# A change to a kernel

A Trainium2 kernel in raw Bass. Each change is traced through the code before it is run; then its result is given, and at the end why.

## The inputs

From the reference program:

~~~python
D_MODEL = 2048
BATCH = 1
SEQ = 256
DEPTH = 1
ATTN_WIDTH = D_MODEL // 2
HEAD_DIM_ATTN = 128
N_HEADS_ATTN = ATTN_WIDTH // HEAD_DIM_ATTN
DILATION_PATTERNS = ((128, 1), (512, 4), (2048, 16))
RET_WIDTH = D_MODEL // 2
N_HEADS_RET = 4
RET_V_DIM = RET_WIDTH // N_HEADS_RET
RET_QK_DIM = RET_V_DIM // 2
RET_CHUNK = 128
MIX_WIDTH = ATTN_WIDTH + RET_WIDTH
IN_SPLIT_SIZES = (ATTN_WIDTH, ATTN_WIDTH, ATTN_WIDTH, ATTN_WIDTH,
                  N_HEADS_RET * RET_QK_DIM, N_HEADS_RET * RET_QK_DIM, RET_WIDTH, RET_WIDTH)
IN_PROJ_WIDTH = sum(IN_SPLIT_SIZES)
IN_SPLIT_IDX = tuple(int(i) for i in np.cumsum(IN_SPLIT_SIZES)[:-1])
NORM_EPS = 1e-6
MASK_VALUE = -1e30
DEPTH_2 = 2
N_A = DEPTH_2 // 2
N_B = DEPTH_2 - N_A
A_QK_DIM = 128
A_V_DIM = 2 * A_QK_DIM
A_HEADS = D_MODEL // A_V_DIM
A_WIDTH = A_HEADS * A_V_DIM
B_HEAD_DIM = 128
B_HEADS = D_MODEL // B_HEAD_DIM
B_WIDTH = B_HEADS * B_HEAD_DIM
BLOCK = 128
NEG = -1e30
EPS = 1e-5
_drawn_inputs = setup_inputs
def setup_inputs(seed=0):
    out = dict(first_inputs(seed))
    for name, value in second_inputs(seed + 1).items():
        if name != "x":
            out[name + "_2"] = value
    return out
def setup_inputs(seed=0):
    import zlib
    import numpy as np
    out = dict(_drawn_inputs(seed))
    spreads = {}
    factors = {'norm_gain': 8.0,
     'b_ada': 3.62,
     'final_gain': 2.694,
     'b_mod_2': 5.839,
     'a_lam_k2_2': 8.0,
     'a_subln_g_2': 8.0,
     'kv_b_mod_2': 8.0}
    for name, (base, spread) in spreads.items():
        noise = np.random.default_rng([zlib.crc32(name.encode()), seed]).standard_normal(out[name].shape)
        drawn = base * np.exp(spread * noise) if base else spread * noise
        out[name] = __import__('jax').numpy.asarray(drawn.astype(out[name].dtype))
    for name, factor in factors.items():
        out[name] = (out[name] * factor).astype(out[name].dtype)
    return out
~~~

## The kernel

This version passes the check below. Parts that the changes do not touch are left out, as marked.

~~~python
import math
from contextlib import ExitStack
import numpy as np
import concourse.bass as bass
from concourse import mybir
F32 = mybir.dt.float32
F32R = mybir.dt.float32r
ALU = mybir.AluOpType
ACT = mybir.ActivationFunctionType
P = 128
D = 2048
SEQ = 256
TT = SEQ // P
KT = D // P
CHUNK = 512
STEP_KT = 2
STEPS = KT // STEP_KT
# ... lines 18 to 24 stand in the diff
RET_HEADS = 4
DIFF_HEADS = 8
FOX_HEADS = 16
HEAD = 128
# ... lines 29 to 45 left out
STEP_AT = [{h: s for s, h in enumerate(STEP_HALVES)}] + 2 * [{2 * s: s for s in range(1, 19)}]
# ... lines 47 to 95 left out
WEIGHT_CHUNKS = sum(n for _, _, n, _ in WEIGHT_RUNS)
# ... lines 97 to 106 left out
def gemv_steps(pair):
    n = PAIR_TILES.get(pair, 0)
    first = HEAD_TILES + sum(k for p, k in PAIR_TILES.items() if p < pair)
    if pair == 4:
        return [(h, first + i) for i, h in enumerate((0, 1, 3, 4, 6, 9, 10))]
    begin, end = {3: (0, 16), 5: (0, 15), 8: (1, 9), 18: (1, 9), 22: (0, 7), 9: (6, 16), 19: (5, 16)}.get(pair, (1, 14))
    return [(begin + i * ((end - begin) / n), first + i) for i in range(n)]
def evac_at(pair):
    return 4 * (pair - sum(p < pair for p in UNIT_PAIRS))
def units_before(pair):
    return UNITS_OF_PAIR * sum(p < pair for p in UNIT_PAIRS)
# ... lines 118 to 123 left out
def rounds_at(pair, h):
# ... lines 125 to 127 left out
    if pair in TURN_ENDS and h == TURN_END_AT:
        return [(TURN_ENDS[pair], r) for r in range(GATED_ROUNDS, TURNS)]
# ... lines 130 to 195 left out
def two_blocks(nc, a, out):
# ... lines 197 to 217 left out
    HEAD_ROOTS = {key: n for n, key in enumerate(k for k in ROOTS if k[0] == "head")}
    ROOTS = {key: n for n, key in enumerate(ROOTS)}
    with ExitStack() as ctx:
# ... lines 221 to 224 left out
        def sem(name):
            return ctx.enter_context(nc.semaphore(name))
        resid = sb("resid", [P, TT, D])
        act_parts = sb("act_parts", [P, KT, 2, SEQ], F32R)
        act_hi, act_lo = act_parts[:, :, 0], act_parts[:, :, 1]
        with nc.sbuf_tensor("late_hi", [P, COVER - LEAD, STEP_KT, CHUNK], F32R) as late_hi, \
                nc.sbuf_tensor("rest_of_q_and_k", [P, (2 * TT - 1) * D], F32), \
                nc.sbuf_tensor("early_hi", [P, LEAD, STEP_KT, CHUNK], F32R) as early_hi:
            pass
        area = sb("area", [P, 3, TT, D])
        Q, K, V = 0, 1, 2
        heads = area[:].rearrange("p w t (u n) -> p w (t u) n", n=SEQ)
        w_hi = sb("w_hi", [P, LEAD, STEP_KT, CHUNK], F32R)
        with nc.sbuf_tensor("raw", [P, SLOTS, STEP_KT, CHUNK], F32) as raw:
            pass
        w_lo = sb("w_lo", [P, SLOTS, STEP_KT, CHUNK], F32R)
        gw = sb("gw", [P, GEMV_RING, D])
        c_act = sb("c_act", [P, D])
# ... lines 243 to 275 left out
        side = sb("side", [P, 2, CHUNK])
        banks = [psum(f"bank{i}", [P, CHUNK]) for i in range(8)]
        acc_banks, t_bank, s_banks, o_bank = banks[0:4], banks[4], banks[5:7], banks[7]
        ident_landed = sem("ident_landed")
        vecs_landed = sem("vecs_landed")
        c_landed = [sem(f"c_landed{i}") for i in range(2)]
        decays_landed = sem("decays_landed")
# ... lines 283 to 291 stand in the diff
        hi_ready = sem("hi_ready")
        lo_ready = sem("lo_ready")
        half_used = sem("half_used")
# ... lines 295 to 302 left out
        head_kept = sem("head_kept")
# ... lines 304 to 310 left out
        gemv_used = sem("gemv_used")
# ... lines 312 to 324 left out
        unit_kept = sem("unit_kept")
        dve_chain = sem("dve_chain")
        consts_ready = sem("consts_ready")
# ... lines 328 to 333 stand in the diff
        sigmoid_to_dve = sem("sigmoid_to_dve")
        lam_products = sem("lam_products")
        lam_exped = sem("lam_exped")
# ... lines 337 to 351 left out
        def spare(n):
            return probs[:, n % 3 * CHUNK:(n % 3 + 1) * CHUNK]
# ... lines 354 to 359 left out
            if isinstance(value, int) and value <= 0:
                return
            eng.wait_ge(s, value)
# ... lines 363 to 368 stand in the diff
            return decay_table(h + 1) if h + 1 < RET_HEADS else side[:, 1]
        def q_cols(layer, u):
            if is_ret(layer, u):
                return 1024 + (u - DIL_HEADS) * WIDE
            return u * HEAD
        def k_src(layer, u, tt):
            if is_ret(layer, u):
                c = q_cols(layer, u) + HEAD
                return area[:, Q, tt, c:c + HEAD]
            return area[:, K, tt, u * HEAD:(u + 1) * HEAD]
# ... lines 379 to 387 left out
            return probs[:, s * w:(s + 1) * w]
        def blocks(layer):
            return ((0, 256), (256, 512)) if layer == 0 else ((0, 128), (128, 384))
# ... lines 391 to 406 stand in the diff
        def part(q, tt):
            if q in (6, 7):
                return area[:, K, tt, 1024 + (q - 6) * CHUNK:1024 + (q - 5) * CHUNK]
            which, col = (V, 1024 + (q - 8) * CHUNK) if q >= 8 else (q // 2, q % 2 * CHUNK)
            return area[:, which, tt, col:col + CHUNK]
        def part_scale(q):
            return QK_SCALE if q in (0, 1, 7) else 1.0
        def turn_bank(m, r):
            return banks[4 + r % TURN_BANKS]
        def row_places(layer):
            return area[:, K, 1], area[:, Q, 1]
        def y_place(layer):
            return V if layer else Q
# ... lines 420 to 432 left out
        MOD_SRC = ([(a["t_ada"], D * i) for i in range(3)] + [(a["t_mod0"], D * i) for i in range(3)]
                   + [(a["t_kv_mod"], D * i) for i in range(2)] + [(a["t_mod1"], D * i) for i in range(3)])
        DECAY_LOADS, DECAY_LOADS_AT, BIAS_LOADS_AT = 4, 60, 56
        gate_rows = nc.dram_tensor("gate_rows", (3, D), F32, kind="Internal").ap()
        forget_sums = nc.dram_tensor("forget_sums", (FOX_HEADS, 384), F32, kind="Internal").ap()
# ... lines 438 to 446 stand in the diff
                            (side[:, 0], a["t_fwd"]), (side[:, 1], a["t_bwd"]))[n]
                sp.dma_start(dst, src).then_inc(decays_landed, 16)
            def load_step(row, j):
                sp.dma_start(raw[:, j % SLOTS].rearrange("p k n -> p (k n)"), w_steps[bass.ds(row, P), :]
# ... lines 451 to 457 stand in the diff
                load_step(k * P, k)
                if k == DECAY_LOADS_AT:
                    sp.wait_ge(head_lo, KT)
                if 0 <= k - DECAY_LOADS_AT < DECAY_LOADS:
                    decay_load(k - DECAY_LOADS_AT)
                if 0 <= k - BIAS_LOADS_AT < 2:
                    i = k - BIAS_LOADS_AT
                    sp.dma_start(bias[:, i], a["t_dil"][i]).then_inc(bias_first, 16)
            with sp.Fori(0, WEIGHT_CHUNKS) as i:
                for j in range(STEPS):
                    k = FRONT_STEPS + j
                    sp.wait_ge(half_used, i * STEPS + (k - SLOTS + 1))
                    load_step(i * (STEPS * P) + k * P, j)
            for n in range(2 * TT):
                tt, cols = n // 2, slice(n % 2 * D // 2, (n % 2 + 1) * D // 2)
                sp.wait_ge(resid_ready, 2 * TT + n + 1)
                sp.dma_start(out[0, tt * P:(tt + 1) * P, cols], resid[:, tt, cols]).then_inc(stored, 16)
            sp.wait_ge(stored, 16 * 2 * TT)
        @block.gpsimd
        def _(pool):
# ... lines 478 to 485 stand in the diff
                b, k = mod_at(g)
                src, row = MOD_SRC[b]
                pool.dma_start(dst, src[row + k * P:row + (k + 1) * P].rearrange("p (t n) -> p t n", t=TT)
                               ).then_inc(landed, 16)
                if b - 1 in GATES and k == GEMV_RING - 1:
# ... lines 491 to 495 left out
            def inverse_root(key):
# ... lines 497 to 503 left out
                elif key[0] == "x":
                    pool.wait_ge(consts_ready, 1)
                    pool.wait_ge(x_squared, TT)
                    nc.gpsimd.tensor_scalar(mean_sq[:], square_sums[:], 1.0 / D, NORM_EPS,
# ... lines 508 to 523 left out
            def loads_after(pair):
                steps = gemv_steps(pair)
                for h in range(PAIR_STEPS):
                    if steps_of(pair, h):
                        layer, s = steps_of(pair, h)
                        if root_at(layer, s) is not None:
                            inverse_root(("head", layer, root_at(layer, s)))
                    for i, (at, g) in enumerate(steps):
                        if h <= at < h + 1 and g + GEMV_RING < MODS * KT:
                            if pair in NORM_PAIR and i == max(len(steps) - GEMV_RING, 0):
                                inverse_root(("norm", NORM_PAIR.index(pair), 0))
                                pool.wait_ge(raw_landed[LEAD - 1], 16 * (2 * pair + 3))
                            load(g + GEMV_RING)
                    if steps_of(pair, h):
                        layer, s = steps_of(pair, h)
                        if layer == 2 and 2 <= s + 1 < UNITS[2]:
                            mask_row(s + 1)
# ... lines 541 to 551 stand in the diff
                loads_after(p)
                if p == max(PAIR_TILES):
                    store_gate(2)
                if p in NORM_PAIR:
                    inverse_root(("norm", NORM_PAIR.index(p), 1))
                if p == PAIRS - 1:
                    for tt in range(TT):
                        inverse_root(("norm", 2, tt))
# ... lines 560 to 576 stand in the diff
                        held = in_bank_before(n, q, later)
                        if held and held[1]:
                            pe.wait_ge(evacuated, 2 * (CLOSED[1].index(held[0]) + 1))
# ... lines 580 to 582 left out
                for i, (q, kt) in enumerate(FRONT[n]):
# ... lines 584 to 588 left out
                    for tt in range(TT):
                        dst = banks[2 * bank_of(q, later) + tt][:]
                        hi = act_hi[:, kt, tt * P:(tt + 1) * P]
                        lo = act_lo[:, kt, tt * P:(tt + 1) * P]
                        nc.tensor.matmul(dst, hi, w_hi[:, n % LEAD, i], start=(kt == first), stop=False)
                        nc.tensor.matmul(dst, hi, w_lo[:, n % SLOTS, i], start=False, stop=False)
                        last = nc.tensor.matmul(dst, lo, w_hi[:, n % LEAD, i], start=False, stop=(kt == stop - 1))
                last.then_inc(half_used, 1)
            def turn_round(m, src, r):
                wait(pe, turned_lo, TURNS * (m - 1) + (r - TURN_BANKS + 1 if r >= TURN_BANKS else 0))
# ... lines 599 to 616 left out
            def unit_half(p, h):
# ... lines 618 to 625 left out
                for k in range(UNIT_KT):
                    kt = UNIT_KT * a + k
                    cols = slice(k * P, (k + 1) * P)
                    if kt == 0:
                        nc.tensor.matmul(bank[:], hi[:, cols], act_parts[:, kt].rearrange("p b t -> p (b t)"),
                                         start=True, stop=False)
                    last = nc.tensor.matmul(bank[:, 0:SEQ], lo[:, cols], act_hi[:, kt], start=False, stop=False)
                    if kt:
                        last = nc.tensor.matmul(bank[:], hi[:, cols], act_parts[:, kt].rearrange("p b t -> p (b t)"),
# ... lines 635 to 641 left out
            def tile_products(c, j, k, tt, w=None):
                kt = STEP_KT * j + k
                w = w_hi[:, j % LEAD] if w is None else w
                dst = acc_banks[2 * c + tt][:]
                hi = act_hi[:, kt, tt * P:(tt + 1) * P]
                lo = act_lo[:, kt, tt * P:(tt + 1) * P]
                nc.tensor.matmul(dst, hi, w[:, k], start=(kt == 0), stop=False)
                nc.tensor.matmul(dst, hi, w_lo[:, j % SLOTS, k], start=False, stop=False)
                return nc.tensor.matmul(dst, lo, w[:, k], start=False, stop=(kt == KT - 1))
# ... lines 651 to 686 left out
            def tile_round(m, i):
                tt, q = TILE_ROUNDS[i]
                wait(pe, turned_lo, TURNS * (m - 1) + (i - TURN_BANKS + 1 if i >= TURN_BANKS else 0))
                for k in range(4):
                    kt = 4 * q + k
                    last = nc.tensor.transpose(turn_bank(m, i)[:, k * P:(k + 1) * P],
                                               resid[:, tt, kt * P:(kt + 1) * P], ident[:])
                last.then_inc(turned, 1)
            def normed_pair(m, layer):
                p = TURN_PAIR[m]
                done = TURNS * (m - 1)
# ... lines 698 to 733 left out
                for h in range(COVER, PAIR_STEPS):
                    if h < STEPS:
                        pe.wait_ge(turned_hi, done + TURNS)
                        pe.wait_ge(turned_lo, done + TURNS)
                    half(p, h)
            def turn_rounds(p, h):
                for m, r in rounds_at(p, h):
                    layer = {1: 0, 3: 1, 6: 2}.get(m)
                    if layer is None:
# ... lines 743 to 745 left out
                        turn_round(m, resid, r)
# ... lines 747 to 751 left out
                    pe.wait_ge(gated, 8 * layer + TT * (2 * r * P // CHUNK + 1))
                    turn_round(m, area[:, y_place(layer)], r)
            def begun_pair(p):
                m = TURN_PAIR.index(p)
                for h in range(PAIR_STEPS):
                    if p in UNIT_PAIRS and h in (0, 2):
                        pe.wait_ge(turned_hi, TURNS * (m - 1) + (h + 2) * TURNS // 4)
                        pe.wait_ge(turned_lo, TURNS * (m - 1) + (h + 2) * TURNS // 4)
                    elif p not in UNIT_PAIRS and h < STEPS:
                        pe.wait_ge(turned_hi, TURNS * (m - 1) + h + 1)
                        pe.wait_ge(turned_lo, TURNS * (m - 1) + h + 1)
# ... lines 763 to 782 left out
            def scores_step(layer, s):
                units, u0 = UNITS[layer], UNIT0[layer]
                if layer == 0 and s < units:
# ... lines 786 to 789 left out
                    for tt in range(TT):
                        nc.tensor.transpose(t_bank[:, tt * P:(tt + 1) * P], area[:, Q, tt, c:c + HEAD], ident[:])
# ... lines 792 to 795 left out
                if 0 <= s - 1 < units:
# ... lines 797 to 800 left out
                    else:
                        pe.wait_ge(unit_kept, FIRST_Q_UNIT[layer] + u + 1)
                        q, k = heads[:, Q, u], heads[:, K, u]
# ... lines 804 to 809 left out
                    else:
                        for tt, (c0, c1) in enumerate(blocks(layer)):
# ... lines 812 to 814 left out
            def values_step(layer, s):
                units, u0, o0 = UNITS[layer], UNIT0[layer], OUT0[layer]
                if has_probs(layer, s - 2):
# ... lines 818 to 824 left out
                    for tt, (c0, c1) in enumerate(blocks(layer)):
# ... lines 826 to 830 left out
                if 0 <= s - 3 < units and out_of(layer, s - 3) is not None:
# ... lines 832 to 845 left out
                    for tt in range(TT):
                        keys = TT if layer == 0 else tt + 1
                        for j in range(keys):
                            at = j * SEQ + tt * P if layer == 0 else (tt if j == 0 else 2) * P
                            last = nc.tensor.matmul(o_bank[:, tt * w:(tt + 1) * w], pt[:, at:at + P],
                                                    area[:, V, j, c:c + w], start=(j == 0), stop=(j == keys - 1))
                    last.then_inc(weighed, 1)
            def forget_scores():
                pe.wait_ge(forget_split, 2)
                pe.wait_ge(t_free, T[("forget_rows",)])
                dst = t_bank[0:FOX_HEADS, 0:SEQ]
                for kt in range(KT):
                    nc.tensor.matmul(dst, wf_hi[:, kt], act_hi[:, kt], start=(kt == 0), stop=False)
                    nc.tensor.matmul(dst, wf_lo[:, kt], act_hi[:, kt], start=False, stop=False)
                    last = nc.tensor.matmul(dst, wf_hi[:, kt], act_lo[:, kt], start=False, stop=(kt == KT - 1))
                last.then_inc(t_ready, 1)
            def forget_turn():
                pe.wait_ge(forget_copied, 1)
                pe.wait_ge(t_free, T[("forget",)])
                for tt in range(TT):
                    last = nc.tensor.transpose(t_bank[:, tt * FOX_HEADS:(tt + 1) * FOX_HEADS],
                                               side[0:FOX_HEADS, 0, tt * P:(tt + 1) * P],
# ... lines 868 to 903 left out
            attention_pair(25)
            attention_pair(26)
            begun_pair(27)
# ... lines 907 to 913 stand in the diff
                act.wait_ge(raw_landed[j % SLOTS], landed)
                wait(act, half_used, half + (1 - LEAD))
                nc.scalar.copy(w_hi[:, b], raw[:, j % SLOTS]).then_inc(hi_ready, 1)
# ... lines 917 to 920 left out
            def decay_powers(n):
# ... lines 922 to 925 left out
                nc.scalar.activation(decay_table(n), side[:, 0], ACT.Exp, scale=decay[:, n:n + 1])
                nc.scalar.activation(decay_other(n), side[:, 1], ACT.Exp,
# ... lines 928 to 934 left out
            def silu_gate(layer):
                def copy_out(i, p0, c):
                    if p0 == GATE_PAIR[0]:
                        act.wait_ge(decay_used, RET_HEADS)
                    for tt in range(TT):
                        wait(act, gated, i * 4 + (8 * layer + 4 * (p0 - GATE_PAIR[layer]) + 2 * c + tt - 1))
                        nc.scalar.activation(side[:, tt], acc_banks[2 * c + tt][:], ACT.Silu).then_inc(evacuated, 1)
                return copy_out
            def split_early(p, h):
                act.wait_ge(raw_landed[h], 16 * (2 * p + 1))
                nc.scalar.copy(early_hi[:, h], raw[:, h]).then_inc(hi_ready, 1)
            def split_late(p, n):
                act.wait_ge(raw_landed[COVER + n], 16 * (2 * p + 2))
                nc.scalar.copy(late_hi[:, n], raw[:, COVER + n]).then_inc(hi_ready, 1)
            def square_chunk(n):
                act.wait_ge(summed, TT * (n + 1))
                for tt in range(TT):
                    wait(act, chunk_squared, TT * n + tt)
                    nc.scalar.activation(probs_t[:, 0], resid[:, tt, n * CHUNK:(n + 1) * CHUNK], ACT.Square,
                                         accum_out=chunk_squares[:, tt, n:n + 1]).then_inc(chunk_squared, 1)
            def tile_round(m, n, i, shift):
                tt, q = TILE_ROUNDS[i]
                layer = n - 1
                if i in BY_HALVES:
                    for n2 in range(2):
                        act.wait_ge(tile_shifted, 2 * (len(BY_HALVES) * layer + BY_HALVES.index(i)) + n2 + 1)
                        kt = 4 * q + 2 * n2
                        nc.scalar.copy(act_hi[:, kt:kt + 2, tt * P:(tt + 1) * P],
                                       side[:, tt, n2 * SEQ:(n2 + 1) * SEQ].rearrange("p (k t) -> p k t", k=2)
                                       ).then_inc(turned_hi if n2 else first_hi, 1)
                    return
                act.wait_ge(turned, TURNS * (m - 1) + i + 1)
                act_at = BY_ACT.index(i)
                if act_at >= 3:
                    act.wait_ge(turned_lo, TURNS * (m - 1) + BY_ACT[act_at - 3] + 1)
# ... lines 970 to 979 left out
            def turn_tiles(m, n, shift):
                act.wait_ge(scales_ready, n)
                def split(j):
                    k = PAIR_STEPS * TURN_PAIR[m] + j
                    act.wait_ge(raw_landed[j], 16 * (k // SLOTS + 1))
# ... lines 985 to 1000 left out
            def last_pair(p):
                for h in range(STEPS - LEAD):
                    chunk_halves(0, 2, 2 * p, [h + LEAD])
                for j in range(STEPS):
                    act.wait_ge(raw_landed[j], 16 * (2 * p + 2))
# ... lines 1006 to 1066 left out
            def plain_round(m, r):
                act.wait_ge(turned, TURNS * (m - 1) + r + 1)
                nc.scalar.copy(act_hi[:, 2 * r:2 * r + 2], banks[4 + r % TURN_BANKS][:].rearrange(
                    "p (k t) -> p k t", k=2)).then_inc(turned_hi, 1)
            def turn_round(m, n, r, shift):
                act.wait_ge(turned, TURNS * (m - 1) + r + 1)
# ... lines 1073 to 1078 left out
            def gate_rows_of(layer):
                act.wait_ge(weighed, OUT0[layer] + OUTS[layer])
                act.wait_ge(gate_stored, 16 * (layer + 1))
                act.dma_start(area[:, K, 0], row_of(gate_rows[layer])).then_inc(gate_landed, 16)
            def norm_rows(layer):
                gain, shift = row_places(layer)
                act.wait_ge(weighed, OUT0[layer] + OUTS[layer])
                act.dma_start(gain, row_of(a["final_gain"] if layer == 0 else a["ln_g_2"][layer - 1])
                              ).then_inc(rows_landed, 16)
                if layer:
                    act.dma_start(shift, row_of(a["ln_b_2"][layer - 1])).then_inc(rows_landed, 16)
# ... lines 1090 to 1096 left out
            def exp_step(layer, s):
                units, u0, o0 = UNITS[layer], UNIT0[layer], OUT0[layer]
                if 0 <= s - 1 < units and not is_ret(layer, s - 1):
# ... lines 1100 to 1106 left out
                    for tt, (c0, c1) in enumerate(blocks(layer)):
# ... lines 1108 to 1140 left out
            def load_row(u):
                act.wait_ge(forget_stored, 32)
                act.dma_start(forget_bias(u), row_of(forget_sums[u])).then_inc(row_landed[u % 2], 16)
            def sigmoid_exp(n, cols):
                act.wait_ge(sigmoid_to_act, 2 * n + 1)
                nc.scalar.activation(ls[:, 2, 0:cols], ls[:, 1, 0:cols], ACT.Exp).then_inc(sigmoid_to_dve, 1)
            def sigmoid_ln(n, cols):
                act.wait_ge(sigmoid_to_act, 2 * n + 2)
                nc.scalar.activation(ls[:, 4, 0:cols], ls[:, 3, 0:cols], ACT.Ln).then_inc(sigmoid_to_dve, 1)
            def lambda_loads():
                act.wait_ge(turned_lo, TURNS * 2)
                for n, name in enumerate(("a_lam_q1_2", "a_lam_q2_2", "a_lam_k1_2", "a_lam_k2_2")):
                    act.dma_start(probs[:, n * HEAD:(n + 1) * HEAD], row_of(a[name][0])).then_inc(lambda_landed, 16)
                act.dma_start(subln[:], row_of(a["a_subln_g_2"][0])).then_inc(lambda_landed, 16)
            def forget_loads():
                act.wait_ge(weighed, OUT0[1] + OUTS[1])
                act.dma_start(w_forget.rearrange("p k n -> p (k n)"), a["t_forget"]).then_inc(forget_landed, 16)
                act.dma_start(b_forget[:], row_of(a["kv_b_f_2"])).then_inc(forget_landed, 16)
                act.dma_start(neg_upto[:], a["t_neg_upto"]).then_inc(forget_landed, 16)
            def silu_of_c(n):
# ... lines 1161 to 1174 stand in the diff
                                     scale=scale, bias=shift).then_inc(head_hi, 1)
                wait(act, head_lo, kt - 1)
                nc.scalar.activation(side[:, kt % 2, 0:SEQ].rearrange("p (t n) -> p t n", t=TT), src, ACT.Identity,
                                     scale=scale, bias=shift).then_inc(head_shifted, 1)
            def head_step(n):
                split_high(n, n, 16 * (n // SLOTS + 1))
# ... lines 1181 to 1199 stand in the diff
            def front():
                for m in range(2, FRONT_STEPS + LEAD):
                    n = m - LEAD
# ... lines 1203 to 1208 left out
                    head_step(m)
# ... lines 1210 to 1212 left out
                    if at == C_AT:
                        silu_of_c(2)
# ... lines 1215 to 1219 left out
            def keep_at(which, first, scale=1.0, col=0):
                return keep(lambda i, p0, c, tt: area[:, which, tt, bass.ds(
                    i * (2 * CHUNK) + (col + (2 * (p0 - first) + c) * CHUNK), CHUNK)], scale)
# ... lines 1223 to 1231 left out
            pair(0, 9, keep_at(V, 9))
            pair(0, 10, keep_at(V, 9))
# ... lines 1234 to 1247 left out
            pair(0, 19, keep_at(V, 19))
            pair(0, 20, None)
            pair(0, 21, None)
            pair(0, 22, keep_at(V, 21))
# ... lines 1252 to 1262 left out
        def _(dve):
# ... lines 1264 to 1286 left out
            def gemv_step(g):
                b, k = mod_at(g)
                w, landed, count = gemv_slot(g)
                dve.wait_ge(silu_ready, 1 if b <= ADA_GATE else 2)
                dve.wait_ge(landed, count)
                nc.vector.tensor_tensor_reduce(out=w, in0=w, in1=c_act[:].rearrange("p (t n) -> p t n", t=TT),
                                               scale=1.0, scalar=0.0, op0=ALU.mult,
                                               op1=ALU.add, accum_out=products[:, b, k:k + 1]
                                               ).then_inc(gemv_used, 1)
            def head_finish(kt):
                dve.wait_ge(gemv_used, 2 * kt + 2)
# ... lines 1298 to 1305 left out
            def head_low(kt):
                dve.wait_ge(head_hi, kt + 1)
                dve.wait_ge(head_shifted, kt + 1)
# ... lines 1309 to 1315 stand in the diff
                dve.wait_ge(root_ready, 1)
                nc.vector.tensor_scalar(area[:, Q, 1], resid[:, 1], rstd[:, 1:2], None, ALU.mult
                                        ).then_inc(xhat_ready, 1)
# ... lines 1319 to 1328 left out
            def add_part(n):
                for q in closed_at(n, 1):
                    dve.wait_ge(half_used, n + 1)
                    dve.wait_ge(parted, 2 * (CLOSED[0].index(q) + 1))
                    for tt in range(TT):
                        dst, bank = part(q, tt), banks[2 * bank_of(q, 1) + tt][:]
                        first = part(q, tt)
                        if q in (6, 7):
                            dst = ret_qk[:, tt, q - 6]
                            first, bank = (a.rearrange("p (h e) -> p h e", e=HEAD) for a in (first, bank))
                        nc.vector.scalar_tensor_tensor(out=dst, in0=bank, scalar=part_scale(q), in1=first,
# ... lines 1340 to 1370 left out
            def finish_mod(b):
                dve.wait_ge(gemv_used, KT * (b + 1))
                nc.vector.tensor_tensor(mod[:, b], products[:, b], vecs[:, VEC_BIAS + KT * b:VEC_BIAS + KT * (b + 1)],
                                        ALU.add).then_inc(mod_ready, 1)
            def gate_y(layer):
                heads = ((4, 8, 10, 12), (2, 4, 6, 8), (4, 8, 12, 16))[layer]
                def take(i, p0, c):
                    p1 = p0 - GATE_PAIR[layer]
                    dve.wait_ge(finished, OUT0[layer] + heads[2 * p1 + c])
                    for tt in range(TT):
                        y = area[:, y_place(layer), tt, bass.ds(i * (2 * CHUNK) + (2 * p1 + c) * CHUNK, CHUNK)]
                        dve.wait_ge(evacuated, evac_at(p0) + 2 * c + tt + 1)
                        nc.vector.tensor_tensor(y, y, side[:, tt], ALU.mult).then_inc(gated, 1)
# ... lines 1384 to 1389 left out
            def chunk_cols(layer, p0, c):
                n = 2 * (p0 - OUT_PAIR[layer]) + c
                return slice(n * CHUNK, (n + 1) * CHUNK)
            def gate_chunk(layer, p0, c):
                dve.wait_ge(half_used, PAIR_STEPS * p0 + STEPS * (c + 1))
                dve.wait_ge(gate_landed, 16 * (layer + 1))
                for tt in range(TT):
                    nc.vector.tensor_tensor(side[:, tt], acc_banks[2 * c + tt][:],
                                            area[:, K, 0, chunk_cols(layer, p0, c)], ALU.mult).then_inc(evacuated, 1)
            def sum_chunk(layer, p0, c):
                n = 2 * (p0 - OUT_PAIR[layer]) + c
                cols = chunk_cols(layer, p0, c)
                for tt in range(TT):
                    x = resid[:, tt, cols]
                    dve.wait_ge(evacuated, evac_at(p0) + 2 * c + tt + 1)
                    nc.vector.scalar_tensor_tensor(out=x, in0=x, scalar=DN_ALPHA if layer else 1.0, in1=side[:, tt],
# ... lines 1406 to 1408 left out
                for tt in range(TT):
                    dve.wait_ge(summed, 8 * layer + 2 * n + tt + 1)
                    nc.vector.bn_stats(stats[:, tt, n], resid[:, tt, cols]).then_inc(measured, 1)
            def last_pair(p0):
                c = 1
                first_col = slice(D - 2 * CHUNK, D - CHUNK)
# ... lines 1415 to 1425 left out
                for tt in range(TT):
                    nc.vector.tensor_tensor(side[:, tt], acc_banks[tt][:], area[:, K, 0, first_col], ALU.mult
                                            ).then_inc(evacuated, 1)
                low(LEAD + 1)
                for tt in range(TT):
                    dve.wait_ge(evacuated, base + tt + 1)
                    nc.vector.scalar_tensor_tensor(out=resid[:, tt, first_col], in0=resid[:, tt, first_col],
                                                   scalar=DN_ALPHA, in1=side[:, tt], op0=ALU.mult, op1=ALU.add
                                                   ).then_inc(summed, 1)
                low(LEAD + 2)
                for tt in range(TT):
                    dve.wait_ge(summed, 8 * 2 + 4 + tt + 1)
                    nc.vector.bn_stats(stats[:, tt, 2], resid[:, tt, first_col]).then_inc(measured, 1)
                low(LEAD + 3)
                gain, shift = row_places(2)
                half_row = [slice(n * D // 2, (n + 1) * D // 2) for n in range(2)]
                cols = slice(D - CHUNK, D)
                for tt in range(TT):
# ... lines 1444 to 1447 left out
                    nc.vector.tensor_tensor(side[:, tt], acc_banks[2 * c + tt][:], area[:, K, 0, cols], ALU.mult
                                            ).then_inc(evacuated, 1)
                    dve.wait_ge(evacuated, evac_at(p0) + 2 * c + tt + 1)
                    nc.vector.scalar_tensor_tensor(out=resid[:, tt, cols], in0=resid[:, tt, cols], scalar=DN_ALPHA,
                                                   in1=side[:, tt], op0=ALU.mult, op1=ALU.add).then_inc(summed, 1)
                    dve.wait_ge(summed, 8 * 2 + 6 + tt + 1)
                    nc.vector.bn_stats(stats[:, tt, 3], resid[:, tt, cols]).then_inc(measured, 1)
# ... lines 1455 to 1459 left out
                    for x in half_row:
                        nc.vector.scalar_tensor_tensor(out=resid[:, tt, x], in0=resid[:, tt, x],
# ... lines 1462 to 1464 left out
                    for n, x in enumerate(half_row):
                        dve.wait_ge(normed, 4 * TT + 2 * tt + n + 1)
                        nc.vector.scalar_tensor_tensor(out=resid[:, tt, x], in0=resid[:, tt, x],
                                                       scalar=rstd[:, tt:tt + 1], in1=shift[:, x],
                                                       op0=ALU.mult, op1=ALU.add).then_inc(resid_ready, 1)
            def pair(p, take=None):
                gemv = gemv_steps(p)
                for h in range(PAIR_STEPS):
# ... lines 1473 to 1501 left out
                    if (p, h) == (FORGET_PAIR, FORGET_COPY):
                        dve.wait_ge(t_ready, T[("forget_rows",)] + 1)
                        for n, used in enumerate((forget_copied, t_free)):
                            cols = slice(n * P, (n + 1) * P)
                            nc.vector.tensor_copy(side[0:FOX_HEADS, 0, cols], t_bank[0:FOX_HEADS, cols]
# ... lines 1507 to 1524 left out
            def scale_turn(n, shift, scale):
# ... lines 1526 to 1533 left out
                if gain is None:
# ... lines 1535 to 1541 left out
            def turn_round(m, n, r, shift):
                dve.wait_ge(turned_hi, TURNS * (m - 1) + r + 1)
                for k in range(2):
                    kt = 2 * r + k
                    nc.vector.tensor_scalar(side[:, r % 2, k * SEQ:(k + 1) * SEQ],
# ... lines 1547 to 1550 left out
                nc.vector.tensor_tensor(act_lo[:, 2 * r:2 * r + 2], side[:, r % 2].rearrange("p (k t) -> p k t", k=2),
# ... lines 1552 to 1558 left out
            def plain_round(m, r):
                dve.wait_ge(turned_hi, TURNS * (m - 1) + r + 1)
                nc.vector.tensor_tensor(act_lo[:, 2 * r:2 * r + 2],
                                        banks[4 + r % TURN_BANKS][:].rearrange("p (k t) -> p k t", k=2),
                                        act_hi[:, 2 * r:2 * r + 2].bitcast(F32), ALU.subtract).then_inc(turned_lo, 1)
            def square_most():
# ... lines 1565 to 1567 left out
                link(nc.vector.tensor_scalar(most_squares[:], most_squares[:], 1.0 / D, NORM_EPS, ALU.mult, ALU.add))
            def norm_pair_end(layer, m, n, shift, scale):
                p0 = NORM_PAIR[layer]
                cols = slice(D - CHUNK, D)
                x = resid[:, :, cols]
                steps = PAIR_STEPS * (p0 + 1)
                turn_shift = kv_shift if layer else shift
                def gate_tile(tt):
# ... lines 1576 to 1579 left out
                    nc.vector.tensor_tensor(side[:, tt], acc_banks[2 + tt][:], area[:, K, 0, cols], ALU.mult
                                            ).then_inc(evacuated, 1)
                def sum_tile(tt):
                    dve.wait_ge(evacuated, evac_at(p0) + 2 + tt + 1)
                    nc.vector.scalar_tensor_tensor(out=x[:, tt], in0=x[:, tt], scalar=DN_ALPHA if layer else 1.0,
                                                   in1=side[:, tt], op0=ALU.mult, op1=ALU.add).then_inc(summed, 1)
# ... lines 1586 to 1594 left out
                def spread_tile(tt):
                    if layer == 0:
                        dve.wait_ge(measured, tt + 1)
                        nc.vector.scalar_tensor_tensor(out=mean_sq[:, tt:tt + 1], in0=chunk_squares[:, tt, 3:4],
                                                       scalar=1.0 / D, in1=most_squares[:, tt:tt + 1], op0=ALU.mult,
# ... lines 1600 to 1613 left out
                def shift_halves(i):
                    tt, q = TILE_ROUNDS[i]
                    dve.wait_ge(turned, TURNS * (m - 1) + i + 1)
# ... lines 1617 to 1624 left out
                def low_halves(i):
# ... lines 1626 to 1631 left out
                    dve.wait_ge(turned_hi, TURNS * (m - 1) + i + 1)
# ... lines 1633 to 1635 left out
                def low_round(i):
                    tt, q = TILE_ROUNDS[i]
                    dve.wait_ge(turned_hi, TURNS * (m - 1) + i + 1)
# ... lines 1639 to 1861 left out
        for i, (q, kt) in enumerate(units):
# ... lines 1863 to 1900 left out
~~~

## The check

Each version is built for the chip and then run in the instruction-level simulator with its race detector on. The run must end, and the outputs must be finite and agree with the reference within bounds. A version can fail by a data race, a semaphore race, a deadlock, NaN or inf, wrong values, a read of memory that it has not written, or a refusal by the build. The simulator fills memory that was never written with NaN and refuses most reads of bytes that still belong to an earlier tile. The race detector takes semaphore waits and drains, with what follows from them, as order. Queue order serves between TensorE's matmuls and transposes, except in the row-tile case below; on another engine it does not order a compute instruction's write after an earlier compute instruction's read, whatever the distance. It also counts as data races, when nothing orders them, two engines on one PSUM bank and 32-partition quadrant, reads included; two matmuls from different row tiles of one tiling mode into one bank and quadrant; and two Pool instructions in which different Q7 cores both read or both write the same 16 partitions, the cores being counted from each operand's start partition. A wait on an engine's compute instruction covers its earlier compute instructions. Most reads of SBUF or PSUM bytes last written under another tensor's name are refused, padding included.

## Change 1, to the kernel above

~~~diff
--- before.py
+++ after.py
@@ -18,7 +18,6 @@
 SLOTS = 8
 LEAD = 4
 GEMV_RING = 3
-HEAD_RING = 4
 TURN_BANKS = 4
 TURNS = KT // 2
 DIL_HEADS = 8
@@ -283,9 +282,10 @@
         lambda_landed = sem("lambda_landed")
         forget_landed = sem("forget_landed")
         bias_first = sem("bias_first")
+        x_begun = sem("x_begun")
         x_landed = [sem(f"x_landed{tt}") for tt in range(TT)]
         raw_landed = [sem(f"raw_landed{i}") for i in range(SLOTS)]
-        gw_landed = [sem(f"gw_landed{i}") for i in range(HEAD_RING)]
+        gw_landed = [sem(f"gw_landed{i}") for i in range(GEMV_RING)]
         rows_landed = sem("rows_landed")
         bias_landed = [sem(f"bias_landed{i}") for i in range(2)]
         stored = sem("stored")
@@ -328,6 +328,8 @@
         forget_split = sem("forget_split")
         forget_copied = sem("forget_copied")
         silu_ready = sem("silu_ready")
+        ones_ready = sem("ones_ready")
+        c_spread = sem("c_spread")
         xhat_ready = sem("xhat_ready")
         scales_ready = sem("scales_ready")
         sigmoid_to_act = sem("sigmoid_to_act")
@@ -363,6 +365,7 @@
         def forget_bias(u):
             return bias[:].rearrange("p a n -> p (a n)")[:, u % 2 * 384:(u % 2 + 1) * 384]
         diagonal = bias[:, 1, CHUNK - P:CHUNK]
+        c_row, ones = area[0:1, V, 0], side[0:1, 0, 0:P]
         def decay_table(h):
             return area[:, K, h // 2, 1024 + (h % 2) * 512:1024 + (h % 2) * 512 + 512]
         def decay_other(h):
@@ -391,16 +394,10 @@
         def row_of(v):
             return v.rearrange("(a n) -> a n", a=1).broadcast_to([P, v.shape[0]])
         def row_slot(g):
-            return g % HEAD_RING if g < 3 * HEAD_RING else g % GEMV_RING
-        def row_before(g):
-            return next((f for f in range(g - 1, -1, -1) if row_slot(f) == row_slot(g)), None)
+            return g % GEMV_RING
         def gemv_slot(g):
             i = row_slot(g)
-            if i < GEMV_RING:
-                dst = gw[:, i].rearrange("p (t n) -> p t n", t=TT)
-            else:
-                dst = area[:, (K, V)[i - GEMV_RING], :, 1024:2048]
-            return dst, gw_landed[i], 16 * sum(row_slot(f) == i for f in range(g + 1))
+            return gw[:, i].rearrange("p (t n) -> p t n", t=TT), gw_landed[i], 16 * (g // GEMV_RING + 1)
         def mod_at(g):
             return (g % 2, g // 2) if g < HEAD_TILES else (g // KT, g % KT)
         ret_qk = area[:, Q, :, 1024:2048].rearrange("p t (h c e) -> p t c h e", c=2, e=HEAD)
@@ -438,9 +435,12 @@
         block = ctx.enter_context(nc.Block())
         @block.sync
         def _(sp):
-            sp.dma_start(resid[:, 1], a["x"][0, P:2 * P]).then_inc(x_landed[1], 16)
-            sp.dma_start(c_act[:], row_of(a["c"][0])).then_inc(c_landed[0], 16)
+            sp.dma_start(c_row, a["c"]).then_inc(c_landed[0], 16)
+            for n in range(2):
+                cols = slice(n * D // 2, (n + 1) * D // 2)
+                sp.dma_start(resid[:, 1, cols], a["x"][0, P:2 * P, cols]).then_inc(x_landed[1], 16)
             sp.dma_start(vecs[:], a["t_vecs"]).then_inc(vecs_landed, 16)
+            sp.wait_ge(x_landed[1], 32)
             def decay_load(n):
                 dst, src = ((decay[:, 0:4], row_of(a["ret_decay_logit_f"][0])),
                             (decay[:, 4:8], row_of(a["ret_decay_logit_b"][0])),
@@ -451,7 +451,7 @@
                              ).then_inc(raw_landed[j % SLOTS], 16)
             for k in range(FRONT_STEPS):
                 if k == 2:
-                    sp.wait_ge(gw_landed[1], 16)
+                    sp.wait_ge(gw_landed[2], 16)
                 if k < LEAD_STEPS:
                     wait(sp, lo_ready, k - HEAD_LEAD + 1)
                 wait(sp, half_used, k - SLOTS + 1)
@@ -478,8 +478,8 @@
             pool.memset(minus_half[:], -0.5).then_inc(consts_ready, 1)
             def load(g):
                 dst, landed, _ = gemv_slot(g)
-                if row_before(g) is not None:
-                    pool.wait_ge(gemv_used, row_before(g) + 1)
+                if g >= GEMV_RING:
+                    pool.wait_ge(gemv_used, g - GEMV_RING + 1)
                 if g == 3 * KT + GEMV_RING - 1:
                     pool.wait_ge(gemv_used, 3 * KT)
                     pool.dma_start(c_act[:], row_of(a["c_2"][0])).then_inc(c_landed[1], 16)
@@ -541,11 +541,11 @@
                 if pair == ATTENTION_PAIR[2] - 1:
                     mask_row(0)
                     mask_row(1)
-            pool.wait_ge(x_landed[0], 16)
+            pool.wait_ge(x_begun, 16)
             load(0)
             load(1)
             inverse_root(("x",))
-            pool.wait_ge(raw_landed[1], 16)
+            pool.wait_ge(raw_landed[0], 16)
             for g in range(2, HEAD_TILES + GEMV_RING):
                 load(g)
             for p in range(FIRST_PAIR, PAIRS):
@@ -560,17 +560,25 @@
         @block.tensor
         def _(pe):
             def head():
+                pe.wait_ge(ones_ready, 1)
+                pe.wait_ge(c_landed[0], 16)
+                for n in range(4):
+                    nc.tensor.matmul(banks[4 + n][:], ones, c_row[:, n * CHUNK:(n + 1) * CHUNK], start=True, stop=True
+                                     ).then_inc(c_spread, 1)
                 pe.wait_ge(ident_landed, 16)
                 pe.wait_ge(xhat_ready, TT)
                 for r in range(TURNS):
+                    if r == 4:
+                        pe.wait_ge(silu_ready, 1)
                     for tt in range(TT):
                         for k in range(2):
                             kt = 2 * r + k
                             last = nc.tensor.transpose(banks[r][:, (2 * tt + k) * P:(2 * tt + k + 1) * P],
                                                        area[:, Q, tt, kt * P:(kt + 1) * P], ident[:])
                     last.then_inc(head_turned, 1)
-                pe.wait_ge(head_kept, TURNS)
             def front_step(n):
+                if n < 2:
+                    pe.wait_ge(head_kept, 4 * (n + 1))
                 for q, kt in FRONT[n]:
                     later = later_part(q, kt)
                     if kt == (PARTED[q] if later else 0):
@@ -907,7 +915,9 @@
             last_pair(PAIRS - 1)
         @block.scalar
         def _(act):
-            act.dma_start(resid[:, 0], a["x"][0, 0:P]).then_inc(x_landed[0], 16)
+            for n, landed in enumerate((x_begun, x_landed[0])):
+                cols = slice(n * D // 2, (n + 1) * D // 2)
+                act.dma_start(resid[:, 0, cols], a["x"][0, 0:P, cols]).then_inc(landed, 16)
             act.dma_start(ident[:], a["t_ident"]).then_inc(ident_landed, 16)
             def split_high(half, j, landed):
                 b = j % LEAD
@@ -1161,14 +1171,22 @@
                 act.wait_ge(c_landed[n - 1], 16)
                 nc.scalar.activation(c_act[:], c_act[:], ACT.Silu).then_inc(silu_ready, 1)
             def head_x():
+                def spread_silu(n):
+                    act.wait_ge(c_spread, n + 1)
+                    return nc.scalar.activation(c_act[:, n * CHUNK:(n + 1) * CHUNK], banks[4 + n][:], ACT.Silu)
+                spread_silu(0)
+                spread_silu(1)
+                act.wait_ge(x_begun, 16)
                 act.wait_ge(x_landed[0], 16)
                 nc.scalar.activation(area[:, Q, 0], resid[:, 0], ACT.Square,
                                      accum_out=square_sums[:, 0:1]).then_inc(x_squared, 1)
-                silu_of_c(1)
+                spread_silu(2)
+                spread_silu(3).then_inc(silu_ready, 1)
                 act.wait_ge(root_ready, 1)
                 nc.scalar.activation(area[:, Q, 0], resid[:, 0], ACT.Copy, scale=rstd[:, 0:1]).then_inc(xhat_ready, 1)
             def head_kt(kt):
                 act.wait_ge(head_scaled, kt + 1)
+                act.wait_ge(head_kept, kt // 2 + 1)
                 src = area[:, Q, :, kt * P:(kt + 1) * P]
                 scale, shift = scales[:, 0, kt:kt + 1], mod[:, ADA_SHIFT, kt:kt + 1]
                 nc.scalar.activation(act_hi[:, kt].rearrange("p (t n) -> p t n", t=TT), src, ACT.Identity,
@@ -1181,19 +1199,20 @@
             act.wait_ge(consts_ready, 1)
             nc.scalar.activation(lam[:, 7:8], minus_half[:, 0:1], ACT.Silu)
             head_x()
-            head_step(0)
-            head_step(1)
-            for r in range(TURNS):
+            def head_keep(r):
                 act.wait_ge(head_turned, r + 1)
                 nc.scalar.copy(area[:, Q, :, 2 * r * P:2 * (r + 1) * P],
                                banks[r][:].rearrange("p (t n) -> p t n", t=TT)).then_inc(head_kept, 1)
-            act.wait_ge(head_kept, TURNS)
+            head_step(0)
+            for r in range(6):
+                head_keep(r)
             head_kt(0)
+            for r in range(6, TURNS):
+                head_keep(r)
+            head_step(1)
             def keep_part(n):
                 for q in closed_at(n, 0):
                     act.wait_ge(half_used, n + 1)
-                    if q == 6:
-                        act.wait_ge(gemv_used, 3 * HEAD_RING)
                     for tt in range(TT):
                         nc.scalar.activation(part(q, tt), banks[2 * bank_of(q, 0) + tt][:], ACT.Copy,
                                              scale=part_scale(q)).then_inc(parted, 1)
@@ -1309,7 +1328,8 @@
                 nc.vector.tensor_tensor(act_lo[:, kt], side[:, kt % 2, 0:SEQ], act_hi[:, kt].bitcast(F32),
                                         ALU.subtract).then_inc(head_lo, 1)
             def head():
-                dve.wait_ge(x_landed[1], 16)
+                nc.vector.memset(ones, 1.0).then_inc(ones_ready, 1)
+                dve.wait_ge(x_landed[1], 32)
                 nc.vector.tensor_tensor_reduce(out=area[:, Q, 1], in0=resid[:, 1], in1=resid[:, 1], scale=1.0,
                                                scalar=0.0, op0=ALU.mult, op1=ALU.add,
                                                accum_out=square_sums[:, 1:2]).then_inc(x_squared, 1)
~~~

### Trace

1. The hunks in order:
   - HEAD_RING is removed.
   - `x_begun` is added and `gw_landed` shrinks from 4 to 3 semaphores.
   - `ones_ready` and `c_spread` are added.
   - `c_row` (area, partition 0, V, tt 0) and `ones` (side, partition 0, 128 columns) are new views.
   - The ring is always `g % 3`.
   - SP loads one row of c and x half 1 in two DMAs, then waits for 32. Its k == 2 gate moves to `gw_landed[2]`.
   - Pool's load wait is rewritten. Its gates become `x_begun` and `raw_landed[0]`.
   - PE spreads c into banks 4 to 7, gates r == 4 on `silu_ready`, and moves the `head_kept` wait into front_step.
   - ACT splits x half 0, does Silu out of PSUM, adds `head_kept` to head_kt, reorders the head, and drops the q == 6 wait.
   - DVE writes `ones` and waits for 32.

2. Ring. Load(0), (1) and (2) take slots 0, 1 and 2 with no wait. Load(3) waits for `gemv_used` 1, which is gemv 0 on slot 0. Load(34) uses slot 1 and waits for 32, which covers gemv 31. The largest load keeps the same distance of 3. Gemv g waits for `16 * (g // 3 + 1)`: g = 5 gives 32 on slot 2, after loads 2 and 5. Load(5) is issued only after `gemv_used` 3, and gemv 2 had already needed 16 on that semaphore, so no wait can be met by a mixture of increments. Load 50 is `3 * KT + 2`. It still waits for 48 before c_2 overwrites `c_act`. The ring closes.

3. Do the removed slots leave a needed wait behind? The fourth slot was area K, columns 1024 to 2047, and the q == 6 wait protected the gemv reads of that area before part(6) wrote there. Every gemv now uses `gw`, so K receives no row loads and the removed wait has nothing to protect.

4. Who writes `c_row` before PE reads it? SP does, with `sp.dma_start(c_row, a["c"])`, a [1, 2048] row into the [1, 2048] view of area. PE waits for `c_landed[0]` 16. `ones` is memset by DVE and PE waits for `ones_ready` 1. Both are written under their own tensor names, area and side. The four matmuls are fp32, K = 1, M = 128, N = 512, and both operands start at partition 0. Each output is 2048 bytes, exactly one bank, within the Trainium skill's PSUM page limit of 512 fp32 columns. A sum of one product broadcasts c to all 128 partitions.

5. Can banks 4 to 7 collide? PE increments `c_spread` on each matmul, and ACT reads bank 4 + n after n + 1. While ACT reads bank 4, PE may write bank 5, a different bank. Transposes r = 0 to 3 write banks 0 to 3. At r == 4 PE waits for `silu_ready` 1, carried by the fourth Silu, which covers the earlier three reads. The K = 1 matmul and the K = 128 transpose in bank 4 are therefore ordered by semaphore too, not by queue order alone.

6. Is `c_act` whole when gemv reads it? Four Silu calls write columns 0 to 2047, and the last gives `silu_ready` 1, on which `gemv_step` waits. The second Silu still waits for `c_landed[1]` and makes 2. The old whole-row DMA into `c_act` is gone, so nothing else writes it at the start.

7. `ones` shares bytes with `side[:, 0, 0:256]`, which head_kt(0) overwrites. ACT has already waited for `c_spread` 4, after all four matmuls, and those followed the memset. Both WAR and WAW close. For `c_row`, part(4) writes V columns 0 to 1023 only after a `half_used` from a front step, and PE issued the spreads before that; a wait on an engine's compute instruction covers its earlier compute instructions.

8. x loading. ACT's two halves of tile 0 go to `x_begun` and `x_landed[0]`; ACT waits for both at 16 before the square. SP's two halves go to one semaphore, and both DVE and SP wait for the full 32, so a partial mixture cannot satisfy a 16. The DMA page of the Trainium skill says only the full count means all data landed, and 32 is the full count here. Tile 0's squares and tile 1's squares give `x_squared` 2, the inverse root follows, and the Copy into Q waits for `root_ready`.

9. SP and Pool gates as a cycle: Pool load(2) waits for `raw_landed[0]` 16, from SP k = 0. SP k = 2 waits for `gw_landed[2]` 16, from load(2). SP k = 0 needs only c, x and vecs issued and x landed. No cycle. The second increment of `raw_landed[0]`, at k = 8, waits for `half_used` 1, so it cannot stand in for the first.

10. Head keeps. For r = 0 PE reads Q columns 0 to 255 of both tiles, ACT waits for `head_turned` 1, then writes those same columns. r = 5 covers kt 10 and 11; r = 7 covers 14 and 15. head_kt(0) comes after r = 5 and waits for `head_kept` 1; head_kt(15) needs 15 // 2 + 1 = 8. Each ACT read of Q has its write completed. Keeps 6 and 7 write columns 1536 to 2047, apart from columns 0 to 127 that head_kt(0) reads.

11. front_step(0) waits for 4, freeing banks 0 to 3, and front_step(1) waits for 8. Would step 0 touch bank 4 or above? The w_hi slot index i holds STEP_KT = 2 units, so step 0 opens at most two parts, four banks. The choice of pair is in `bank_of`, which is left out; a first allocation of pairs 0 and 1 matches the wait. Besides, the kt 0 operand appears only after keep 5, so only banks 6 and 7 could remain exposed.

12. Deadlock in ACT's new order: `head_step(1)` now follows head_kt(0), which waits for `head_scaled` 1. That value comes from DVE head_finish(0), after gemv 0 and 1, which need `silu_ready` and loads 0 and 1; all precede head_step(1). PE's transposes 6 and 7 need `silu_ready`, xhat and `ident_landed`, none of which waits for a front step, so keeps 6 and 7 cannot block on a front step. If DVE split the low part of weight step 1 before head_finish(0), it would wait for `hi_ready` 2 and close a cycle. The DVE head schedule is left out and gives no printed line for that order; SP's loads come after gemv tiles 0 and 1, which suits the gemv going first.

13. Weighing. No printed line gives a race, an unwritten read or an illegal operand. The riskiest new access is PE's transposing into banks 4 to 7 after ACT reads c there; `pe.wait_ge(silu_ready, 1)` at r == 4 closes it. The remaining risk is the unprinted DVE order in step 12, a possible hang, and after it the unprinted bank choice. The forecast is a pass.

Verdict before the run: it passes the check (chance of passing: 73 in 100).

### Result

The version passed the check. It also gave the right result on a Trainium2 chip.

## Why change 1 passed

A near version failed with a semaphore race:

~~~text
SemaphoreRace: Pool (I-339) waits for semaphore $108 x_landed0 >= 16, which can be met by Activation (I-8614) (incremented it to 16) and also by Activation (I-8615) (incremented it to 32): on hardware the wait may pass after either.
~~~

From that version to this one (the hunks that bear on the fault; 3 others are left out):

~~~diff
--- before.py
+++ after.py
@@ -284,7 +283,8 @@
         forget_landed = sem("forget_landed")
         bias_first = sem("bias_first")
+        x_begun = sem("x_begun")
         x_landed = [sem(f"x_landed{tt}") for tt in range(TT)]
         raw_landed = [sem(f"raw_landed{i}") for i in range(SLOTS)]
-        gw_landed = [sem(f"gw_landed{i}") for i in range(HEAD_RING)]
+        gw_landed = [sem(f"gw_landed{i}") for i in range(GEMV_RING)]
         rows_landed = sem("rows_landed")
         bias_landed = [sem(f"bias_landed{i}") for i in range(2)]
@@ -548,5 +542,5 @@
                     mask_row(0)
                     mask_row(1)
-            pool.wait_ge(x_landed[0], 16)
+            pool.wait_ge(x_begun, 16)
             load(0)
             load(1)
@@ -922,7 +916,7 @@
         @block.scalar
         def _(act):
-            for n in range(2):
+            for n, landed in enumerate((x_begun, x_landed[0])):
                 cols = slice(n * D // 2, (n + 1) * D // 2)
-                act.dma_start(resid[:, 0, cols], a["x"][0, 0:P, cols]).then_inc(x_landed[0], 16)
+                act.dma_start(resid[:, 0, cols], a["x"][0, 0:P, cols]).then_inc(landed, 16)
             act.dma_start(ident[:], a["t_ident"]).then_inc(ident_landed, 16)
             def split_high(half, j, landed):
@@ -1183,5 +1177,6 @@
                 spread_silu(0)
                 spread_silu(1)
-                act.wait_ge(x_landed[0], 32)
+                act.wait_ge(x_begun, 16)
+                act.wait_ge(x_landed[0], 16)
                 nc.scalar.activation(area[:, Q, 0], resid[:, 0], ACT.Square,
                                      accum_out=square_sums[:, 0:1]).then_inc(x_squared, 1)
~~~

The easiest place to break was the split load of x tile 0. Two DMAs now load it, while Pool wants to go on at the first half.

In the near version both DMAs did `.then_inc(x_landed[0], 16)`, and Pool ran `pool.wait_ge(x_landed[0], 16)`. The message names that wait and both Activation increments, to 16 and to 32. The message shows the fault: where two DMAs raise one semaphore by 16 each, the increment that a wait for 16 does not count must be ordered after that wait or after the increment it counts, and here the two DMAs' increments are ordered neither way. The Trainium skill's DMA page gives the mechanism: two DMAs in flight on one semaphore can fill a count together before the first has landed.

Here `enumerate((x_begun, x_landed[0]))` gives each half its own semaphore. `x_begun` gets one increment of 16, so `pool.wait_ge(x_begun, 16)` has one source. ACT waits for `x_begun` and `x_landed[0]` at 16 each before it squares `resid[:, 0]`, so both halves are covered. Tile 1 may share `x_landed[1]`, because SP and DVE wait for the full 32.

The reused banks hold too. Transposes at `r == 4` wait for `silu_ready`, which follows the fourth read of the spread c. Pool's `raw_landed[0]` wait is ordered before the second load into that slot, since SP at `k == 2` waits for `gw_landed[2]`, and Pool issues load(2) only after its own wait.

The trace in hindsight. The forecast was right. Step 8 decides it in part: it gives the two x semaphores and the full 32, but never tests Pool's `x_begun` wait, the place that broke nearby.

Step 7 is false: "part(4) writes V columns 0 to 1023". It writes 0 to 511, and part(5) writes 512 to 1023; parts 8 and 9 also overwrite `c_row`, at 1024 to 2047.

Step 12 is false: "SP's loads come after gemv tiles 0 and 1". Its loads k = 0 and 1 wait for no gemv tile; the first such gate is at k == 2, on `gw_landed[2]`.

Step 9's `half_used` 1 does not by itself place Pool's wait before the second increment; the k == 2 gate does. It does place that increment after the first, since the front step uses what ACT split after its own wait on `raw_landed[0]`, and that order is enough too.

Steps 11 and 12 rested on left-out lines. The pass settles both doubts, for the checker and for the chip run.

To carry over. When one DMA is split in two and some engine goes on after the first part, check every wait on the old semaphore: a wait for 16 needs a semaphore that only the first part increments, unless the second part's increment is ordered after the wait or after the first part's increment, while a shared semaphore serves waits for the full 32.
